# A change to a kernel

A Trainium2 kernel in raw Bass for eight cores. Each change is traced through the code before it is run; then its result is given, and at the end why.

## The inputs

From the reference program:

~~~python
D_MODEL = 1024
BATCH = 16
SEQ = 256
DEPTH = 2
DEC_BATCH = 4
DEC_SEQ = 1024
PAST_LEN = 512
GRID_W = 64
MIX_WIDTH = 1024
MLA_HEADS = 4
NOPE_DIM = 128
ROPE_DIM = 64
V_DIM = 128
QK_DIM = NOPE_DIM + ROPE_DIM
MLA_WIDTH = MLA_HEADS * V_DIM
Q_LORA = 384
KV_LORA = 256
POOL_GROUPS = 4
POOL_GROUP_DIM = 64
POOL_WIDTH = POOL_GROUPS * POOL_GROUP_DIM
POOL_WINDOWS = (2, 4, 8, 16)
CONV_WIDTH = 256
CONV_K = 3
IN_SPLITS = (Q_LORA, KV_LORA, ROPE_DIM, MLA_WIDTH, POOL_WIDTH, POOL_WIDTH,
             CONV_WIDTH, CONV_WIDTH, CONV_WIDTH, CONV_WIDTH)
IN_WIDTH = sum(IN_SPLITS)
ROPE_BASE = 10000.0
AXIS_DIM = ROPE_DIM // 2
Q_BLOCK = 128
ATTN_SCALE = QK_DIM ** -0.5
EPS = 1e-6
def setup_inputs(seed: int = 0) -> dict:
    key = jax.random.key(seed)
    ks = jax.random.split(key, 24)
    f32 = jnp.float32
    nrm = lambda k, s, sc: jax.random.normal(k, s, f32) * sc
    gain = lambda k, s: 1.0 + 0.1 * jax.random.normal(k, s, f32)
    return {
        "x_prompt": nrm(ks[0], (BATCH, SEQ, D_MODEL), 1.0),
        "x_sample": nrm(ks[1], (DEC_BATCH, DEC_SEQ, D_MODEL), 1.0),
        "cache_ckv": nrm(ks[2], (DEC_BATCH, DEPTH, PAST_LEN, KV_LORA), 1.0),
        "cache_krope": nrm(ks[3], (DEC_BATCH, DEPTH, PAST_LEN, ROPE_DIM), 1.0),
        "c": nrm(ks[4], (DEC_BATCH, D_MODEL), 1.0),
        "c_ctx": nrm(ks[5], (D_MODEL,), 1.0),
        "w_mod": nrm(ks[6], (DEPTH, D_MODEL, 3 * D_MODEL), 0.5 * D_MODEL ** -0.5),
        "b_mod": nrm(ks[7], (DEPTH, 3 * D_MODEL), 0.02),
        "g_norm": gain(ks[8], (DEPTH, D_MODEL)),
        "w_in": nrm(ks[9], (DEPTH, D_MODEL, IN_WIDTH), D_MODEL ** -0.5),
        "g_q": gain(ks[10], (DEPTH, Q_LORA)),
        "w_uq": nrm(ks[11], (DEPTH, Q_LORA, MLA_HEADS * QK_DIM), Q_LORA ** -0.5),
        "g_kv": gain(ks[12], (DEPTH, KV_LORA)),
        "w_ukv": nrm(ks[13], (DEPTH, KV_LORA, MLA_HEADS * (NOPE_DIM + V_DIM)), KV_LORA ** -0.5),
        "pool_w": nrm(ks[14], (DEPTH, POOL_GROUPS, POOL_GROUP_DIM, POOL_GROUP_DIM), POOL_GROUP_DIM ** -0.5),
        "pool_s": gain(ks[15], (DEPTH, POOL_WIDTH)),
        "conv_w": nrm(ks[16], (DEPTH, CONV_K, CONV_WIDTH), CONV_K ** -0.5),
        "w_out": nrm(ks[17], (DEPTH, MIX_WIDTH, D_MODEL), MIX_WIDTH ** -0.5),
        "g_final": gain(ks[18], (D_MODEL,)),
    }
~~~

## The kernel

This version passes the check below. Parts that the changes do not touch are left out, as marked.

~~~python
import contextlib
import numpy as np
import concourse.bass as bass
import concourse.mybir as mybir
from concourse.bass_utils import run_bass_kernel_spmd
F32 = mybir.dt.float32
BF = mybir.dt.bfloat16
AF = mybir.ActivationFunctionType
ALU = mybir.AluOpType
D = 1024
T = 1024
NKEY = 1536
DEPTH = 2
IN_W = 2816
ATTN_SCALE = 192 ** -0.5
EPS = 1e-6
BIG = 1.0e30
NU = 32
WIN_LOADS = [
    (0, 512, [("cq", 0, 0), ("cq", 1, 128), ("cq", 2, 256), ("ckv", 0, 384)]),
    (512, 512, [("ckv", 1, 512), ("kr", 0, 640), ("gm", 0, 768), ("gm", 1, 896)]),
    (1024, 512, [("gm", 2, 1024), ("gm", 3, 1152), ("px", 0, 1280)]),
# ... lines 23 to 26 left out
CHUNK = {(kind, idx): (li, col - c0, w) for li, (c0, w, chunks) in enumerate(WIN_LOADS) for kind, idx, col in chunks}
CONST_A = ("cvec", "b_modT", "g_normT")
CONST_B = ("g_qT", "g_kvT", "pool_sT", "conv_wT", "g_finalT", "convfix")
RING_ORDER = {0: (1, 2, 0), 1: (0, 1, 2)}
GATE_ROW = {"gm": 0, "gp": 4, "gc": 6}
W_CONV, W_SQ, W_PX, W_CKV, W_KR, W_RS, W_ROPE, W_ALL = 0, 3088, 5648, 6672, 8720, 9744, 11792, 12816
def win_slot(l, li):
    return RING_ORDER[l][li % 3]
def wout_slot(l, ob):
    return RING_ORDER[l][ob]
def mod_pieces(l):
    if l == 0:
        return [(0, j) for j in range(16, 24)] + [(1, j) for j in range(8)]
    return [(1, j) for j in range(16, 24)]
def all_pieces():
    return [p for l in range(DEPTH) for p in mod_pieces(l)]
OPENING = [("cq", 0, 0), ("cq", 0, 1), ("cq", 1, 0), ("cq", 1, 1), ("cq", 2, 0), ("cq", 2, 1), ("ckv", 0, 0)]
def stage_steps(l):
    if l == 0:
        steps = [("win",) + tile for tile in OPENING]
        steps += [("win",) + tile for tile in (("ckv", 0, 1), ("ckv", 1, 0), ("ckv", 1, 1), ("kr", 0, 0), ("kr", 0, 1))]
    else:
        steps = [("win", "cq", 0, 0), ("xst", 1), ("win", "cq", 1, 0), ("xn", 1)]
        steps += [("win", kind, idx, 0) for kind, idx in (("cq", 2), ("ckv", 0), ("ckv", 1), ("kr", 0))]
        steps += [("win", kind, idx, 1) for kind, idx in (("cq", 0), ("cq", 1), ("cq", 2), ("ckv", 0), ("ckv", 1), ("kr", 0))]
    steps += [("win", "gm", 0, 0), ("win", "gm", 0, 1), ("nq", 0), ("nq", 1), ("nkv", 0), ("nkv", 1), ("norms",)]
    for idx in (1, 2, 3):
        steps += [("win", "gm", idx, 0), ("win", "gm", idx, 1), ("kn", idx - 1, 0)]
    steps += [("px", jp) for jp in range(4)] + [("kn", 3, 0)]
    prep = []
    for i in range(16):
        h, half = i // 4, i // 2 % 2
        prep.append(("qn" if i % 2 == 0 else "qr", h, half))
        if i % 2 == 1:
            prep.append(("kn", i // 4, 1 + i // 2 % 2))
        if i % 4 == 3:
            prep.append(("pool", 0, i // 4))
    conv = []
    n = 0
    for li in (3, 4, 5):
        for kind, idx, _ in WIN_LOADS[li][2]:
            for half in range(2):
                if kind == "cc" and idx == 1 and half == 0:
                    steps += conv
                    conv = []
                steps.append(("win", kind, idx, half))
                if kind == "cb" and half == 1:
                    conv += [("conv", idx, k) for k in range(7)]
                for _ in range(1 + n % 2):
                    if prep:
                        steps.append(prep.pop(0))
                    if conv:
                        steps.append(conv.pop(0))
                n += 1
    late = [("pooly", 0, 0), ("pooly", 0, 1)] + [("pool", 1, g) for g in range(4)] + [("pooly", 1, 0), ("pooly", 1, 1)]
    late = prep + late
    for kt in range(12):
        steps.append(("v", kt))
        if conv:
            steps.append(conv.pop(0))
        if late and kt > 0:
            steps.append(late.pop(0))
    steps += late + conv
    pieces = mod_pieces(l)
    out, n, due = [], 0, 0
    for s in steps:
        out.append(s)
        if s[0] in ("win", "px"):
            n += 1
            if n > (26 if l == 0 else 16):
                due += 6 if l == 0 else 3
            if due >= 8 and pieces:
                due -= 8
                out.append(("mod",) + pieces.pop(0))
    return out + [("mod",) + p for p in pieces]
def unit(u):
    return u // 16, u // 4 % 4, (u // 16) * 4 + u % 4
def pool_terms(j, g):
    terms = [(j, (0 if j == 0 else 4 if j == 7 else 8 if j % 2 == 0 else 12) + g)]
    if j > 0:
        terms.append((j - 1, (24 if (j - 1) in (1, 3, 5) else 16) + g))
    if j < 7:
        terms.append((j + 1, (28 if j in (1, 3, 5) else 20) + g))
    return terms
class Marks:
    def __init__(self, known, sems):
        self.known, self.sems = known, sems
        self.made, self.count, self.passed = {}, {}, {}
    def sig(self, sem, *names, by=1):
        self.count[sem] = self.count.get(sem, 0) + by
        for n in names:
            self.made[n] = (sem, self.count[sem])
        return self.sems[sem] if self.known else self.sems["any"]
    def at(self, eng, *names):
        if not self.known:
            return [(self.sems["any"], 1)]
        best = {}
        for n in names:
            if n is not None:
                sem, v = self.known[n]
                best[sem] = max(best.get(sem, 0), v)
        out = []
        for sem, v in best.items():
            if self.passed.get((eng, sem), 0) < v:
                self.passed[(eng, sem)] = v
                out.append((self.sems[sem], v))
        return out
class Banks:
    def __init__(self):
        self.of, self.held, self.turn = {}, {}, 0
    def take(self, tile, n=8, bank=None):
        if bank is None:
            bank = self.turn % n
            self.turn += 1
        before = self.held.get(bank)
        self.held[bank] = tile
        self.of[tile] = bank
        return bank, (None if before is None else ("free", before))
def build_once(known, names):
    nc = bass.Bass("TRN2", target_bir_lowering=False)
    dr = {}
    def din(name, shape):
        dr[name] = nc.dram_tensor(name, list(shape), F32, kind="ExternalInput").ap()
    def dout(name, shape):
        dr[name] = nc.dram_tensor(name, list(shape), F32, kind="ExternalOutput").ap()
# ... lines 152 to 160 left out
    with contextlib.ExitStack() as stack:
        def sb(name, shape, dt):
            return stack.enter_context(nc.sbuf_tensor(name, list(shape), dt))
# ... lines 164 to 198 left out
        vtok = hT[:, :, :].rearrange("p a b -> p (a b)")[:, 0:6144]
# ... lines 200 to 221 left out
        psS = [stack.enter_context(nc.psum_tensor("psS%d" % i, [128, 1536], F32)) for i in range(2)]
        psO = [stack.enter_context(nc.psum_tensor("psO%d" % i, [128, 512], F32)) for i in range(2)]
        psG = [psS[i][:, c * 512:(c + 1) * 512] for i in range(2) for c in range(3)] + [psO[0][:, :], psO[1][:, :]]
        sems = {n: stack.enter_context(nc.semaphore("s_" + n)) for n in names}
        m = Marks(known, sems)
        sig, at = m.sig, m.at
        banks = Banks()
        def hsl(half):
            return slice(half * 512, (half + 1) * 512)
        block = stack.enter_context(nc.Block())
        @block.tensor
        def _(e):
            def stat(tile, aps, made, n=8):
                b, free = banks.take(tile, n)
                for s, v in at("pe", free, "ones"):
                    e.wait_ge(s, v)
                for i, ap in enumerate(aps):
                    for s, v in at("pe", made[i]):
                        e.wait_ge(s, v)
                    ins = e.matmul(psG[b], ones[:, :], ap, start=(i == 0), stop=(i == len(aps) - 1))
                ins.then_inc(sig("pe_stat", tile), 1)
            def xstat(n, half):
                stat(("st", n, half), [sqx[half][:, c, :] for c in range(8)], [("sq", n, c, half) for c in range(8)])
            def first_stats():
                tiles = [("st", 0, half) for half in range(2)]
                frees = [banks.take(tiles[half], bank=half) for half in range(2)]
                for s, v in at("pe", "ones"):
                    e.wait_ge(s, v)
                for c in range(8):
                    for half in range(2):
                        for s, v in at("pe", ("sq", 0, c, half)):
                            e.wait_ge(s, v)
                        ins = e.matmul(psG[half], ones[:, :], sqx[half][:, c, :], start=(c == 0), stop=(c == 7))
                        if c == 7:
                            ins.then_inc(sig("pe_stat", tiles[half]), 1)
            def first_mod(k):
                tile = ("mod2", k)
                b, free = banks.take(tile, bank=7)
                for s, v in at("pe", free, ("wmod", 0, k), ("wmod", 0, 8 + k), "scb"):
                    e.wait_ge(s, v)
                for part in range(2):
                    for kk in range(8):
                        ins = e.matmul(psG[b][:, part:part + 1], mfirst[2 * k + part][:, kk * 128:(kk + 1) * 128],
                                       scb[:, kk:kk + 1], start=(kk == 0), stop=(kk == 7))
                ins.then_inc(sig("pe_mod", tile), 1)
            def opening():
                first_mod(0)
                first_mod(1)
                for k in range(8):
                    for i, (kind, idx, half) in enumerate(OPENING):
# ... lines 272 to 281 left out
                        if k == 7:
                            ins.then_inc(sig("pe_win", (kind, 0, idx, half), ("win used", 0, li)), 1)
                    if k + 2 < 8:
                        first_mod(k + 2)
                banks.turn = 7
            def late_pieces():
                b, free = banks.take(("late",))
                for s, v in at("pe", free, "scb"):
                    e.wait_ge(s, v)
                for i in range(8):
                    for s, v in at("pe", ("wmod", 1, 8 + i)):
                        e.wait_ge(s, v)
                    for k in range(8):
                        ins = e.matmul(psG[b][:, i:i + 1], mlate[i][:, k * 128:(k + 1) * 128], scb[:, k:k + 1],
                                       start=(k == 0), stop=(k == 7))
                ins.then_inc(sig("pe_mod", ("late",)), 1)
            def mod_piece(piece):
                tile = ("mod",) + piece
                b, free = banks.take(tile)
                slot = mslot[all_pieces().index(piece) % 3]
                for s, v in at("pe", free, ("wmod",) + piece, "scb"):
                    e.wait_ge(s, v)
                for k in range(8):
                    ins = e.matmul(psG[b][:, 0:1], slot[:, k * 128:(k + 1) * 128], scb[:, k:k + 1],
                                   start=(k == 0), stop=(k == 7))
                ins.then_inc(sig("pe_mod", tile), 1)
            def win(l, kind, idx, half):
                li, off, w = CHUNK[kind, idx]
                slot = ring[win_slot(l, li)]
                b, free = banks.take((kind, l, idx, half))
                for s, v in at("pe", free, ("win", l, li)):
                    e.wait_ge(s, v)
                for k in range(8):
                    for s, v in at("pe", ("h", l, k, half)):
                        e.wait_ge(s, v)
                    ins = e.matmul(psG[b], slot[:, k * w + off:k * w + off + 128], hT[:, k, hsl(half)],
                                   start=(k == 0), stop=(k == 7))
                ins.then_inc(sig("pe_win", (kind, l, idx, half), ("win used", l, li)), 1)
            def px(l, jp):
                li, off, w = CHUNK["px", 0]
                slot = ring[win_slot(l, li)]
                b, free = banks.take(("px", l, jp))
                for s, v in at("pe", free, ("win", l, li)):
                    e.wait_ge(s, v)
                for jj in range(2):
                    j = jp * 2 + jj
                    for k in range(8):
                        ins = e.matmul(psG[b][:, jj * 256:(jj + 1) * 256], hT[:, k, j * 128:(j + 1) * 128],
                                       slot[:, k * w + off:k * w + off + 256], start=(k == 0), stop=(k == 7))
                ins.then_inc(sig("pe_win", ("px", l, jp), ("win used", l, li)), 1)
            def small_tile(l, tile):
                kind, name = tile[0], (tile[0], l) + tile[1:]
                b, free = banks.take(name)
                for s, v in at("pe", free):
                    e.wait_ge(s, v)
                if kind == "v":
                    kt = tile[1]
                    for k in range(2):
                        for s, v in at("pe", ("wkv", l), ("ctxc", l) if kt < 4 else ("ckvall", l, k)):
                            e.wait_ge(s, v)
                        ins = e.matmul(psG[b], ckvall[:, k, kt * 128:(kt + 1) * 128], wkv[:, k, 512:1024],
                                       start=(k == 0), stop=(k == 1))
                elif kind == "pool":
                    _, jh, g = tile
                    for s, v in at("pe", "poolconst", ("px out", l, 2 if jh == 0 else 3)):
                        e.wait_ge(s, v)
                    for jj in range(4):
                        j = jh * 4 + jj
                        terms = pool_terms(j, g)
                        for ti, (i, blk) in enumerate(terms):
                            ins = e.matmul(psG[b][0:64, jj * 128:(jj + 1) * 128],
                                           pxtok[:, i * 256 + g * 64:i * 256 + g * 64 + 64], poolA[:, blk, :],
                                           start=(ti == 0), stop=(ti == len(terms) - 1))
                elif kind == "pooly":
                    _, half, c = tile
                    for gg in range(2):
                        g = 2 * c + gg
                        for s, v in at("pe", ("pooled", l, half, g)):
                            e.wait_ge(s, v)
                        ins = e.matmul(psG[b], pwpad[l][64:128, g, :], pooledT[:, g, :], start=(gg == 0), stop=(gg == 1))
                elif kind == "kn":
                    _, h, kb = tile
                    for k in range(2):
                        for s, v in at("pe", ("wkv", l), ("ctxc", l) if kb == 0 else ("ckvall", l, k)):
                            e.wait_ge(s, v)
                        ins = e.matmul(psG[b], wkv[:, k, h * 128:(h + 1) * 128], ckvall[:, k, kb * 512:(kb + 1) * 512],
                                       start=(k == 0), stop=(k == 1))
                else:
                    _, h, half = tile
                    c0 = h * 128 if kind == "qn" else 512 + h * 128
                    for k in range(3):
                        for s, v in at("pe", ("wq", l), ("cqn", l, k)):
                            e.wait_ge(s, v)
                        ins = e.matmul(psG[b], wq[:, k, c0:c0 + 128], sqs[:, k, hsl(half)], start=(k == 0), stop=(k == 2))
                ins.then_inc(sig("pe_small", name), 1)
# ... lines 377 to 397 left out
            def scores(l, u):
                _, h, t = unit(u)
                for c in range(3):
                    b, free = banks.take(("S", l, u, c), bank=3 * (u % 2) + c)
                    for s, v in at("pe", free, ("kn out", l, h, c), ("qn out", l, h, t // 4)):
                        e.wait_ge(s, v)
                    e.matmul(psG[b], qnT[h][:, t * 128:(t + 1) * 128], knT[h][:, c * 512:(c + 1) * 512],
                             start=True, stop=False)
                    for s, v in at("pe", ("ctxk", l) if c == 0 else ("kr bf", l, c - 1), "poolconst",
                                   ("qr out", l, h, t // 4)):
                        e.wait_ge(s, v)
                    ins = e.matmul(psG[b], qrT[h][0:68, t * 128:(t + 1) * 128], krall[0:68, c * 512:(c + 1) * 512],
                                   start=False, stop=True)
                ins.then_inc(sig("pe_s", ("S", l, u)), 1)
            def spread(l, p):
                b, free = banks.take(("O", l, p), bank=6 + p % 2)
                for s, v in at("pe", free, ("rlo", l, p), "poolconst"):
                    e.wait_ge(s, v)
                for t in range(2):
                    c = (2 * p + t) % 4
                    out = psG[b][:, 256 + t * 128:256 + (t + 1) * 128]
                    e.matmul(out, rhi[:, c:c + 1].broadcast_to([128, 128]), ident[:, :], start=True, stop=False)
                    ins = e.matmul(out, rlo[:, c:c + 1].broadcast_to([128, 128]), ident[:, :], start=False, stop=True)
                ins.then_inc(sig("pe_r", ("R", l, p)), 1)
            def values(l, p):
                _, h, _ = unit(2 * p)
                for kt in range(12):
                    for s, v in at("pe", ("v out", l, kt), ("PT", l, 2 * p), ("PT", l, 2 * p + 1), ("recT", l, p)):
                        e.wait_ge(s, v)
                    ins = e.matmul(psG[6 + p % 2][:, 0:256], vtok[:, kt * 512 + h * 128:kt * 512 + (h + 1) * 128],
                                   probT[p % 3][:, kt, :], start=(kt == 0), stop=(kt == 11))
                ins.then_inc(sig("pe_o", ("Ofull", l, p)), 1)
            def wout(l, half, oc, n):
                ob, mm = oc // 4, oc % 4
                slot = ring[wout_slot(l, ob)]
                b, free = banks.take(("wo", l, oc, half), n)
                for s, v in at("pe", free, ("wout", l, ob)):
                    e.wait_ge(s, v)
                for k in range(8):
                    for s, v in at("pe", ("mix", l, k, half)):
                        e.wait_ge(s, v)
                    ins = e.matmul(psG[b], slot[:, k * 512 + mm * 128:k * 512 + (mm + 1) * 128], mixT[:, k, hsl(half)],
                                   start=(k == 0), stop=(k == 7))
                ins.then_inc(sig("pe_out", ("wo", l, oc, half)), 1)
            def attention(l):
                for s in range(NU):
                    scores(l, s)
                    if s >= 6 and s % 2 == 0:
                        values(l, (s - 6) // 2)
                    if s >= 5 and s % 2 == 1:
                        spread(l, (s - 5) // 2)
                wout(l, 0, 0, 6)
                values(l, 13)
                spread(l, 14)
                wout(l, 0, 1, 6)
                wout(l, 0, 2, 6)
                values(l, 14)
                spread(l, 15)
                wout(l, 0, 3, 6)
                wout(l, 0, 4, 6)
                wout(l, 0, 5, 6)
                values(l, 15)
                wout(l, 0, 6, 6)
                wout(l, 0, 7, 6)
                for oc in range(8):
                    wout(l, 1, oc, 8)
                    if oc == 1 and l + 1 < DEPTH:
                        late_pieces()
                    if oc == 2:
                        xstat(l + 1, 0)
# ... lines 468 to 474 left out
        def _(e):
            def rstd(tile, half, nfeat, out, name, free=None):
                b = banks.of[tile]
                for s, v in at("act", tile, "eps", free):
                    e.wait_ge(s, v)
                e.activation(out=out[:, hsl(half)], in_=psG[b], func=AF.Ln, scale=1.0 / nfeat,
                             bias=epsT[:, 0:1]).then_inc(sig("a_rs", ("free", tile), ("ln", name, half)), 1)
                for s, v in at("act", ("ln", name, half)):
                    e.wait_ge(s, v)
                e.activation(out=out[:, hsl(half)], in_=out[:, hsl(half)], func=AF.Exp,
                             scale=-0.5).then_inc(sig("a_rs", ("rs", name, half)), 1)
            def square(n, c, half):
                for s, v in at("act", ("x", c) if n == 0 else ("res", n - 1, c, half),
                               None if n == 0 else ("PT", n - 1, NU - 1) if half == 0 else ("wo", n - 1, 7, 0)):
                    e.wait_ge(s, v)
                e.activation(out=sqx[half][:, c, :], in_=xT[:, c, hsl(half)],
                             func=AF.Square).then_inc(sig("a_sq", ("sq", n, c, half)), 1)
            def gain(c):
                for s, v in at("act", ("sq", DEPTH, c, 1)):
                    e.wait_ge(s, v)
                e.activation(out=xT[:, c, hsl(1)], in_=xT[:, c, hsl(1)], func=AF.Identity,
                             scale=small["g_finalT"][:, c:c + 1]).then_inc(sig("a_gain", ("gain", c)), 1)
            def modulate(l, c, half):
                for s, v in at("act", ("xn", l, c, half), ("gs", l), ("modT", l, c), ("Ofull", l - 1, 15),
                               ("PT", l - 1, 29)):
                    e.wait_ge(s, v)
                e.activation(out=hT[:, c, hsl(half)], in_=xnb[c % 4], func=AF.Identity, scale=gs[:, l, c:c + 1],
                             bias=modT[:, l, c:c + 1]).then_inc(sig("a_h", ("h", l, c, half)), 1)
            def stage(l):
                for step in stage_steps(l):
                    if step[0] == "win":
                        _, kind, idx, half = step
                        tile = (kind, l, idx, half)
                        if kind == "cq":
                            for s, v in at("act", ("cq out", l, idx, half), ("st", l, 0), ("PT", l - 1, NU - 1) if l else None):
                                e.wait_ge(s, v)
                            e.activation(out=sqs[:, idx, hsl(half)], in_=cqT[idx][:, hsl(half)],
                                         func=AF.Square).then_inc(sig("a_win", ("cqsq", l, idx, half)), 1)
                        elif kind == "ckv":
                            for s, v in at("act", ("ckv out", l, idx, half)):
                                e.wait_ge(s, v)
                            e.activation(out=sqs[:, 3 + idx, hsl(half)], in_=ckvT[:, idx, hsl(half)],
                                         func=AF.Square).then_inc(sig("a_win", ("ckvsq", l, idx, half)), 1)
                        elif kind in GATE_ROW:
                            row = GATE_ROW[kind] + idx
                            for s, v in at("act", tile, ("st", l, 1), ("wo", l - 1, 7, 1) if l else None):
                                e.wait_ge(s, v)
                            e.activation(out=mixT[:, row, hsl(half)], in_=psG[banks.of[tile]],
                                         func=AF.Silu).then_inc(sig("a_win", ("free", tile), ("gate", l, row, half)), 1)
                        elif kind == "cc":
                            for s, v in at("act", tile, ("cqn", l, 2), ("conv", l, 0) if idx else None):
                                e.wait_ge(s, v)
                            e.activation(out=acc[:, hsl(half)], in_=psG[banks.of[tile]],
                                         func=AF.Copy).then_inc(sig("a_win", ("free", tile), ("cc out", l, idx, half)), 1)
                    elif step[0] == "nq":
                        rstd(("nq", l, step[1]), step[1], 384, rs[1], ("q", l), ("Ofull", l - 1, 14) if l else None)
                    elif step[0] == "nkv":
                        rstd(("nkv", l, step[1]), step[1], 256, rs[0], ("kv", l), ("xn", l, 7, 1))
                    elif step[0] == "kn":
                        _, h, kb = step
                        name = ("kn", l, h, kb)
                        for s, v in at("act", name, ("S", l - 1, NU - 1) if l else None):
                            e.wait_ge(s, v)
                        e.activation(out=knT[h][:, kb * 512:(kb + 1) * 512], in_=psG[banks.of[name]],
                                     func=AF.Copy).then_inc(sig("a_kn", ("free", name), ("kn out", l, h, kb)), 1)
                    elif step[0] == "v" and step[1] % 2 == 1:
                        kt = step[1]
                        name = ("v", l, kt)
                        for s, v in at("act", name, ("win used", l, 5)):
                            e.wait_ge(s, v)
                        e.activation(out=vtok[:, kt * 512:(kt + 1) * 512], in_=psG[banks.of[name]],
                                     func=AF.Copy).then_inc(sig("a_v", ("free", name), ("v out", l, kt)), 1)
            def exps(l, u):
                for s, v in at("act", ("Sc", l, u), ("PT", l, u - 5) if u > 4 else ("win used", l, 5),
                               ("rec", l, (u - 4) // 2) if u > 3 else ("rec", l - 1, 15) if l else None,
                               ("pool", l, 1, 3), ("qr", l, 3, 1), ("st", l, 0)):
                    e.wait_ge(s, v)
                e.activation(out=prob[u % 5], in_=ssb[u % 2], func=AF.Exp, scale=-1.0, bias=lowest[:, u % 4:u % 4 + 1],
                             accum_out=sums[:, u % 4:u % 4 + 1]).then_inc(sig("a_exp", ("exp", l, u)), 1)
            def reciprocals(l, p):
                for s, v in at("act", ("R", l, p), ("gateR", l, p - 2) if p > 1 else ("qr out", l, 3, 1)):
                    e.wait_ge(s, v)
                e.activation(out=recT[p % 2], in_=psG[6 + p % 2][:, 256:512],
                             func=AF.Copy).then_inc(sig("a_r", ("recT", l, p)), 1)
            def attention(l):
                for u in range(NU):
                    exps(l, u)
                    if u >= 3 and u % 2 == 1 and u < NU - 1:
                        reciprocals(l, (u - 3) // 2)
                reciprocals(l, 14)
                for c in range(2):
                    square(l + 1, c, 0)
                reciprocals(l, 15)
                for c in range(2, 8):
                    square(l + 1, c, 0)
                rstd(("st", l + 1, 0), 0, D, rs[0], ("x", l + 1), ("Ofull", l, 14))
                for c in range(8):
                    square(l + 1, c, 1)
                    if l + 1 < DEPTH and c > 3:
                        modulate(l + 1, 2 * c - 8, 0)
                        modulate(l + 1, 2 * c - 7, 0)
                    if l + 1 == DEPTH and c < 7:
                        gain(c)
                rstd(("st", l + 1, 1), 1, D, rs[0], ("x", l + 1))
                if l + 1 < DEPTH:
                    for c in range(8):
                        modulate(l + 1, c, 1)
            for s, v in at("act", "const A"):
                e.wait_ge(s, v)
            e.activation(out=scb[:], in_=small["cvec"][:], func=AF.Silu).then_inc(sig("a_scb", "scb"), 1)
            for s, v in at("act", "eps"):
                e.wait_ge(s, v)
            e.activation(out=warm[:], in_=epsT[:], func=AF.Ln).then_inc(sig("a_scb"), 1)
            for c in range(8):
                square(0, c, 0)
# ... lines 590 to 600 left out
        def _(e):
            roped = []
            def first_mod(k):
                name = ("mod2", k)
                for s, v in at("dve", name, "const A"):
                    e.wait_ge(s, v)
                e.tensor_tensor(out=modT[:, 0, k:16:8], in0=psG[7][:, 0:2], in1=small["b_modT"][:, 0, k:16:8],
                                op=ALU.add).then_inc(sig("d_mod", ("free", name), ("modT", 0, k)), 1)
                for s, v in at("dve", ("modT", 0, k)):
                    e.wait_ge(s, v)
                e.scalar_tensor_tensor(out=gs[:, 0, k:k + 1], in0=modT[:, 0, 8 + k:9 + k], scalar=1.0,
                                       in1=small["g_normT"][:, 0, k:k + 1], op0=ALU.add,
                                       op1=ALU.mult).then_inc(sig("d_mod", ("gs", 0, k)), 1)
            def late_pieces():
                for s, v in at("dve", ("late",)):
                    e.wait_ge(s, v)
                e.tensor_tensor(out=modT[:, 1, 8:16], in0=psG[banks.of["late",]][:, 0:8], in1=small["b_modT"][:, 1, 8:16],
                                op=ALU.add).then_inc(sig("d_mod", ("free", ("late",)), ("modT", 1, 15)), 1)
                scales(1)
            def mod_piece(piece):
                l, j = piece
                name = ("mod", l, j)
                for s, v in at("dve", name):
                    e.wait_ge(s, v)
                e.tensor_tensor(out=modT[:, l, j:j + 1], in0=psG[banks.of[name]][:, 0:1], in1=small["b_modT"][:, l, j:j + 1],
                                op=ALU.add).then_inc(sig("d_mod", ("free", name), ("modT", l, j)), 1)
            def scales(l):
                for s, v in at("dve", ("modT", l, 15)):
                    e.wait_ge(s, v)
                e.scalar_tensor_tensor(out=gs[:, l, :], in0=modT[:, l, 8:16], scalar=1.0, in1=small["g_normT"][:, l, :],
                                       op0=ALU.add, op1=ALU.mult).then_inc(sig("d_mod", ("gs", l)), 1)
# ... lines 632 to 643 left out
            def win(l, kind, idx, half):
# ... lines 645 to 650 left out
                if kind == "cq":
                    for s, v in at("dve", ("exp", l - 1, NU - 1) if l else None):
                        e.wait_ge(s, v)
                    e.tensor_copy(out=cqT[idx][:, hsl(half)], in_=ps).then_inc(
                        sig("d_win", ("free", tile), ("cq out", l, idx, half)), 1)
                elif kind == "ckv":
                    for s, v in at("dve", ("h", l, 7, 1) if l else None):
                        e.wait_ge(s, v)
                    e.tensor_copy(out=ckvT[:, idx, hsl(half)], in_=ps).then_inc(
                        sig("d_win", ("free", tile), ("ckv out", l, idx, half)), 1)
                elif kind == "kr":
# ... lines 662 to 668 left out
                elif kind == "cb":
                    for s, v in at("dve", ("cqn", l, 2), ("conv", l, 0) if idx else None):
                        e.wait_ge(s, v)
                    e.tensor_copy(out=cbT[:, hsl(half)], in_=ps).then_inc(
                        sig("d_win", ("free", tile), ("cb out", l, idx, half)), 1)
                elif kind == "ch":
# ... lines 675 to 678 left out
            def norms(l):
# ... lines 680 to 691 left out
                for i in range(2):
# ... lines 693 to 699 left out
                    e.tensor_copy(out=ckvall[:, i, 512:NKEY], in_=ckvT[:, i, :]).then_inc(
                        sig("d_norm", ("ckvall", l, i)), 1)
            def conv(l, i, k):
                cw = small["conv_wT"]
                done = ("conv", l, i)
                for s, v in at("dve", done + (k - 1,) if k else ("z", l, i, 1), "nwb"):
                    e.wait_ge(s, v)
# ... lines 707 to 715 left out
                                                 op0=ALU.mult, op1=ALU.add)
                elif k == 3:
                    ins = e.scalar_tensor_tensor(out=acc[:, 256:1024:256], in0=zT[:, 256:1024:256],
                                                 scalar=nwb[:, l, i, 0:1], in1=acc[:, 256:1024:256], op0=ALU.mult,
                                                 op1=ALU.add)
                else:
                    ins = e.scalar_tensor_tensor(out=acc[:, 255:1023:256], in0=zT[:, 257:1025:256],
                                                 scalar=nwb[:, l, i, 1:2], in1=acc[:, 255:1023:256], op0=ALU.mult,
                                                 op1=ALU.add)
                ins.then_inc(sig("d_conv", done + (k,)), 1)
            def small_tile(l, tile):
                kind, name = tile[0], (tile[0], l) + tile[1:]
                if kind == "kn" or (kind == "v" and tile[1] % 2 == 1):
                    return
                ps = psG[banks.of[name]]
                for s, v in at("dve", name):
                    e.wait_ge(s, v)
                if kind == "v":
                    kt = tile[1]
                    for s, v in at("dve", ("win used", l, 5)):
                        e.wait_ge(s, v)
                    e.tensor_copy(out=vtok[:, kt * 512:(kt + 1) * 512], in_=ps).then_inc(
                        sig("d_small", ("free", name), ("v out", l, kt)), 1)
                elif kind == "pool":
                    _, jh, g = tile
                    for s, v in at("dve", ("pooly", l, 0, g // 2) if jh else ("Ofull", l - 1, 15) if l else None):
                        e.wait_ge(s, v)
                    e.tensor_copy(out=pooledT[:, g, :], in_=ps[0:64, :]).then_inc(
                        sig("d_small", ("free", name), ("pooled", l, jh, g)), 1)
                elif kind == "pooly":
                    _, half, c = tile
                    for s, v in at("dve", ("gate", l, 4 + c, half)):
                        e.wait_ge(s, v)
                    e.scalar_tensor_tensor(out=mixT[:, 4 + c, hsl(half)], in0=ps, scalar=small["pool_sT"][:, l, c:c + 1],
                                           in1=mixT[:, 4 + c, hsl(half)], op0=ALU.mult, op1=ALU.mult).then_inc(
                        sig("d_small", ("free", name), ("mix", l, 4 + c, half)), 1)
                elif kind == "qn":
                    _, h, half = tile
                    for s, v in at("dve", ("S", l - 1, NU - 1) if l else None):
                        e.wait_ge(s, v)
                    e.tensor_copy(out=qnT[h][:, hsl(half)], in_=ps).then_inc(
                        sig("d_small", ("free", name), ("qn out", l, h, half)), 1)
                else:
                    _, h, half = tile
                    for s, v in at("dve", ("S", l - 1, NU - 1) if l else None):
                        e.wait_ge(s, v)
                    rope(name, half, qrT[h][0:64, hsl(half)], ("qr out", l, h, half))
            def xn(l, c, half):
                for s, v in at("dve", ("rs", ("x", l), half), ("Ofull", l - 1, 15),
                               ("h", l, c - 4, half) if c > 3 else ("h", l, c + 4, 0) if half else None):
                    e.wait_ge(s, v)
                e.tensor_tensor(out=xnb[c % 4], in0=xT[:, c, hsl(half)], in1=rs[0][:, hsl(half)],
                                op=ALU.mult).then_inc(sig("d_xn", ("xn", l, c, half)), 1)
            def stage(l):
                for step in stage_steps(l):
                    if step[0] == "win":
                        win(l, *step[1:])
                    elif step[0] == "px":
# ... lines 774 to 776 left out
                        e.tensor_copy(out=pxtok[:, jp * 512:(jp + 1) * 512],
                                      in_=psG[banks.of[("px", l, jp)]]).then_inc(
                            sig("d_win", ("free", ("px", l, jp)), ("px out", l, jp)), 1)
                    elif step[0] == "xn":
                        for c in range(8):
                            xn(l, c, 1)
                    elif step[0] == "norms":
                        norms(l)
                    elif step[0] == "conv" and step[2] < 5:
                        conv(l, *step[1:])
                    elif step[0] == "mod":
                        mod_piece(step[1:])
                    elif step[0] in ("v", "pool", "pooly", "kn", "qn", "qr"):
                        small_tile(l, step)
            def scores_out(l, u):
                for s, v in at("dve", ("S", l, u), ("exp", l, u - 2) if u > 1 else ("conv", l, 1),
                               ("conv", l, 0)):
                    e.wait_ge(s, v)
                e.tensor_scalar(out=ssb[u % 2], in0=psS[u % 2][:, :], scalar1=1.0, scalar2=None, op0=ALU.mult,
                                op1=ALU.min, accum_out=lowest[:, u % 4:u % 4 + 1]).then_inc(
                    sig("d_sc", ("Sc", l, u), *[("free", ("S", l, u, c)) for c in range(3)]), 1)
            def reciprocal(l, p):
                c = (2 * p) % 4
                for s, v in at("dve", ("exp", l, 2 * p + 1), ("rlo", l, p - 2) if p > 1 else ("rlo", l - 1, p + 14) if l else None):
                    e.wait_ge(s, v)
                e.reciprocal(out=rec[:, c:c + 2], in_=sums[:, c:c + 2]).then_inc(sig("d_rec", ("rec", l, p)), 1)
            def finish(l, p):
                half, h, t = unit(2 * p)
                cols = slice(t * 128, t * 128 + 256)
                made = [("mix", l, h, half)] if p % 2 else []
                for s, v in at("dve", ("Ofull", l, p), ("gateR", l, p)):
                    e.wait_ge(s, v)
                e.tensor_tensor(out=mixT[:, h, cols], in0=psG[6 + p % 2][:, 0:256], in1=gateR[p % 2],
                                op=ALU.mult).then_inc(sig("d_fin", ("free", ("O", l, p)), *made), 1)
            def residual(l, half, oc):
                name = ("wo", l, oc, half)
                for s, v in at("dve", name, ("modT", l, 16 + oc)):
                    e.wait_ge(s, v)
                e.scalar_tensor_tensor(out=xT[:, oc, hsl(half)], in0=psG[banks.of[name]],
                                       scalar=modT[:, l, 16 + oc:17 + oc], in1=xT[:, oc, hsl(half)],
                                       op0=ALU.mult, op1=ALU.add).then_inc(
                    sig("d_res", ("free", name), ("res", l, oc, half)), 1)
            def final(c, half):
                for s, v in at("dve", ("rs", ("x", DEPTH), half), ("sq", DEPTH, c, half)):
                    e.wait_ge(s, v)
                e.scalar_tensor_tensor(out=xT[:, c, hsl(half)], in0=xT[:, c, hsl(half)],
                                       scalar=small["g_finalT"][:, c:c + 1], in1=rs[0][:, hsl(half)], op0=ALU.mult,
                                       op1=ALU.mult).then_inc(sig("d_y", ("y", c, half)), 1)
            def attention(l):
                for u in range(NU):
                    scores_out(l, u)
                    if u > 2 and u % 2 == 1:
                        reciprocal(l, (u - 3) // 2)
                    if u >= 6 and u % 2 == 0:
                        finish(l, (u - 6) // 2)
                reciprocal(l, 15)
                residual(l, 0, 0)
                finish(l, 13)
                residual(l, 0, 1)
                residual(l, 0, 2)
                finish(l, 14)
                for oc in (3, 4, 5):
                    residual(l, 0, oc)
                finish(l, 15)
                residual(l, 0, 6)
                residual(l, 0, 7)
                for oc in range(8):
                    residual(l, 1, oc)
                    if oc == 1 and l + 1 < DEPTH:
                        late_pieces()
                    if oc > 3:
                        for c in (2 * oc - 8, 2 * oc - 7):
                            if l + 1 < DEPTH:
                                xn(l + 1, c, 0)
                            else:
                                final(c, 0)
# ... lines 853 to 893 left out
        def _(e):
            pieces = all_pieces()
            def first_mod(k):
                for part in range(2):
                    e.dma_start(out=mfirst[2 * k + part], in_=dr["w_mod"][0, 8 * part + k]).then_inc(
                        sig("mfirst%d" % k, ("wmod", 0, 8 * part + k), by=16), 16)
            def late_pieces(a, b):
                for s, v in at("pool", ("exp", 0, NU - 1), ("mod",) + pieces[15]):
                    e.wait_ge(s, v)
                for i in range(a, b):
                    e.dma_start(out=mlate[i], in_=dr["w_mod"][1, 8 + i]).then_inc(
                        sig("mlate%d" % i, ("wmod", 1, 8 + i), by=16), 16)
            def load_piece(i):
                if i >= len(pieces):
                    return
                l, j = pieces[i]
                for s, v in at("pool", ("mod",) + pieces[i - 3] if i > 2 else None, ("late",) if l > 0 and j > 15 else None):
                    e.wait_ge(s, v)
                e.dma_start(out=mslot[i % 3][:, :], in_=dr["w_mod"][l, j]).then_inc(
                    sig("mslot%d" % (i % 3), ("wmod", l, j), by=16), 16)
            def load_win(l, li, before):
                c0, w, _ = WIN_LOADS[li]
                slot = win_slot(l, li)
                for s, v in at("pool", before):
                    e.wait_ge(s, v)
                e.dma_start(out=ring[slot][:, 0:8 * w], in_=dr["w_in"][l][:, 8 * c0:8 * (c0 + w)]).then_inc(
                    sig("ring%d" % slot, ("win", l, li), by=16), 16)
            def load_wout(l, ob):
                slot = wout_slot(l, ob)
                for s, v in at("pool", ("win used", l, 3 + ob)):
                    e.wait_ge(s, v)
                e.dma_start(out=ring[slot][:, :], in_=dr["w_out"][l, ob]).then_inc(
                    sig("ring%d" % slot, ("wout", l, ob), by=16), 16)
            def load_kv(l):
                for s, v in at("pool", ("v", l - 1, 11) if l else None):
                    e.wait_ge(s, v)
                e.dma_start(out=wkv[:, :, :].rearrange("p k n -> p (k n)"), in_=dr["w_ukv"][l]).then_inc(
                    sig("wkv", ("wkv", l), by=16), 16)
                for k in range(2):
                    e.dma_start(out=ckvall[:, k, 0:512], in_=dr["ctx_ckvT"][l, k * 128:(k + 1) * 128, :]).then_inc(
                        sig("ctxc%d" % l, ("ctxc", l), by=16), 16)
            def load_q(l):
                for s, v in at("pool", ("qr", l - 1, 3, 1) if l else None):
                    e.wait_ge(s, v)
                e.dma_start(out=wq[:, :, :].rearrange("p k n -> p (k n)"), in_=dr["w_uq"][l]).then_inc(
                    sig("wq", ("wq", l), by=16), 16)
            def load_kr(l):
                for s, v in at("pool", ("S", l - 1, NU - 1) if l else None):
                    e.wait_ge(s, v)
                e.dma_start(out=krall[0:64, 0:512], in_=dr["ctx_krT"][l, :, :]).then_inc(
                    sig("ctxk%d" % l, ("ctxk", l), by=16), 16)
# ... lines 945 to 956 left out
            def split(l, p):
                c = (2 * p) % 4
                for s, v in at("pool", ("rec", l, p), ("R", l, p - 2) if p > 1 else ("R", l - 1, p + 14) if l else None):
                    e.wait_ge(s, v)
                e.tensor_copy(out=rhi[:, c:c + 2], in_=rec[:, c:c + 2]).then_inc(sig("p_r", ("rhi", l, p)), 1)
                for s, v in at("pool", ("rhi", l, p)):
                    e.wait_ge(s, v)
                e.tensor_tensor(out=rlo[:, c:c + 2], in0=rec[:, c:c + 2], in1=rhi[:, c:c + 2],
                                op=ALU.subtract).then_inc(sig("p_r", ("rlo", l, p)), 1)
            def gates(l, p):
                half, h, t = unit(2 * p)
                for s, v in at("pool", ("recT", l, p), ("gate", l, h, half),
                               ("free", ("O", l, p - 2)) if p > 1 else ("qr out", l, 3, 1)):
                    e.wait_ge(s, v)
                e.tensor_tensor(out=gateR[p % 2], in0=recT[p % 2], in1=mixT[:, h, t * 128:t * 128 + 256],
                                op=ALU.mult).then_inc(sig("p_g", ("gateR", l, p)), 1)
            def conv_gates(l, i):
                for s, v in at("pool", ("conv", l, i, 4), ("cb out", l, i, 0), ("cb out", l, i, 1)):
                    e.wait_ge(s, v)
                e.tensor_tensor(out=acc, in0=acc, in1=cbT, op=ALU.mult).then_inc(sig("p_conv", ("conv", l, i, 5)), 1)
                for s, v in at("pool", ("conv", l, i, 5), ("gate", l, 6 + i, 0), ("gate", l, 6 + i, 1)):
                    e.wait_ge(s, v)
                e.tensor_tensor(out=mixT[:, 6 + i, :], in0=acc, in1=mixT[:, 6 + i, :], op=ALU.mult).then_inc(
                    sig("p_conv", ("conv", l, i), ("mix", l, 6 + i, 0), ("mix", l, 6 + i, 1)), 1)
# ... lines 981 to 1083 left out
def build_program():
    _, m = build_once({}, ["any"])
    nc, _ = build_once(dict(m.made), sorted(m.count))
    return nc
POOL_WINDOWS = (2, 4, 8, 16)
def _pool_blocks(seq_len):
    L = seq_len
    blocks = np.zeros((32, 128, 128), np.float32)
    for g, w in enumerate(POOL_WINDOWS):
        A = np.zeros((1024, 1024), np.float32)
# ... lines 1094 to 1108 left out
def _rope_tables(L, identity):
# ... lines 1110 to 1112 left out
    else:
        rows = L // 64
        row = np.repeat(np.arange(rows), 64).astype(np.float64)
        col = np.tile(np.arange(64), rows).astype(np.float64)
# ... lines 1117 to 1125 left out
def _win_columns():
    cut = lambda a, n: list(range(a, a + n))
    cols = cut(0, 704) + cut(672, 32) + cut(640, 32) + cut(704, 768) + cut(2496, 256)
    cols += cut(1984, 128) + cut(2240, 128) + cut(1728, 128) + cut(1472, 256)
    return cols + cut(2112, 128) + cut(2368, 128) + cut(1856, 128)
def _uq_columns():
    cols = [h * 192 + i for h in range(4) for i in range(128)]
    for h in range(4):
        r = h * 192 + 128
        cols += list(range(r, r + 64)) + list(range(r + 32, r + 64)) + list(range(r, r + 32))
    return cols
def _by_partition(w):
    n, rows, c = w.shape
    return np.ascontiguousarray(w.reshape(n, rows // 128, 128, c).transpose(0, 2, 1, 3).reshape(n, 128, -1))
_NC_CACHE = {}
def make_in_maps(x_prompt, x_sample, cache_ckv, cache_krope, c, c_ctx, w_mod, b_mod, g_norm, w_in,
# ... lines 1142 to 1146 left out
    def pvec(v):
        v = np.asarray(v)
        lead = v.shape[:-1]
        C = v.shape[-1] // 128
        return np.ascontiguousarray(np.moveaxis(v.reshape(lead + (C, 128)), -1, 0))
# ... lines 1152 to 1199 left out
def kernel(**inputs):
    in_maps = make_in_maps(**inputs)
    if "nc" not in _NC_CACHE:
        _NC_CACHE["nc"] = build_program()
    nc = _NC_CACHE["nc"]
    res = run_bass_kernel_spmd(nc, in_maps, core_ids=list(range(8)))
    return assemble(res.results)
# ... lines 1207 to 1223 left out
~~~

## The check

Each version is built for the chip and then run in the instruction-level simulator with its race detector on. The run must end, and the outputs must be finite and agree with the reference within bounds. A version can fail by a data race, a semaphore race, a deadlock, NaN or inf, wrong values, a read of memory that it has not written, or a refusal by the build. The simulator fills memory that was never written with NaN and refuses most reads of bytes that still belong to an earlier tile.

## Change 1, to the kernel above

~~~diff
--- before.py
+++ after.py
@@ -80,13 +80,11 @@
                 n += 1
     late = [("pooly", 0, 0), ("pooly", 0, 1)] + [("pool", 1, g) for g in range(4)] + [("pooly", 1, 0), ("pooly", 1, 1)]
     late = prep + late
-    for kt in range(12):
-        steps.append(("v", kt))
+    while late or conv:
         if conv:
             steps.append(conv.pop(0))
-        if late and kt > 0:
+        if late:
             steps.append(late.pop(0))
-    steps += late + conv
     pieces = mod_pieces(l)
     out, n, due = [], 0, 0
     for s in steps:
@@ -329,9 +327,9 @@
                         ins = e.matmul(psG[b][:, jj * 256:(jj + 1) * 256], hT[:, k, j * 128:(j + 1) * 128],
                                        slot[:, k * w + off:k * w + off + 256], start=(k == 0), stop=(k == 7))
                 ins.then_inc(sig("pe_win", ("px", l, jp), ("win used", l, li)), 1)
-            def small_tile(l, tile):
+            def small_tile(l, tile, bank=None):
                 kind, name = tile[0], (tile[0], l) + tile[1:]
-                b, free = banks.take(name)
+                b, free = banks.take(name, bank=bank)
                 for s, v in at("pe", free):
                     e.wait_ge(s, v)
                 if kind == "v":
@@ -442,6 +440,9 @@
             def attention(l):
                 for s in range(NU):
                     scores(l, s)
+                    if s < 6:
+                        for kt in (2 * s, 2 * s + 1):
+                            small_tile(l, ("v", kt), bank=6 + kt % 2)
                     if s >= 6 and s % 2 == 0:
                         values(l, (s - 6) // 2)
                     if s >= 5 and s % 2 == 1:
@@ -537,13 +538,12 @@
                             e.wait_ge(s, v)
                         e.activation(out=knT[h][:, kb * 512:(kb + 1) * 512], in_=psG[banks.of[name]],
                                      func=AF.Copy).then_inc(sig("a_kn", ("free", name), ("kn out", l, h, kb)), 1)
-                    elif step[0] == "v" and step[1] % 2 == 1:
-                        kt = step[1]
-                        name = ("v", l, kt)
-                        for s, v in at("act", name, ("win used", l, 5)):
-                            e.wait_ge(s, v)
-                        e.activation(out=vtok[:, kt * 512:(kt + 1) * 512], in_=psG[banks.of[name]],
-                                     func=AF.Copy).then_inc(sig("a_v", ("free", name), ("v out", l, kt)), 1)
+            def value(l, kt):
+                name = ("v", l, kt)
+                for s, v in at("act", name, ("win used", l, 5)):
+                    e.wait_ge(s, v)
+                e.activation(out=vtok[:, kt * 512:(kt + 1) * 512], in_=psG[banks.of[name]],
+                             func=AF.Copy).then_inc(sig("a_v", ("free", name), ("v out", l, kt)), 1)
             def exps(l, u):
                 for s, v in at("act", ("Sc", l, u), ("PT", l, u - 5) if u > 4 else ("win used", l, 5),
                                ("rec", l, (u - 4) // 2) if u > 3 else ("rec", l - 1, 15) if l else None,
@@ -558,6 +558,8 @@
                              func=AF.Copy).then_inc(sig("a_r", ("recT", l, p)), 1)
             def attention(l):
                 for u in range(NU):
+                    if u < 6:
+                        value(l, 2 * u)
                     exps(l, u)
                     if u >= 3 and u % 2 == 1 and u < NU - 1:
                         reciprocals(l, (u - 3) // 2)
@@ -725,18 +727,12 @@
                 ins.then_inc(sig("d_conv", done + (k,)), 1)
             def small_tile(l, tile):
                 kind, name = tile[0], (tile[0], l) + tile[1:]
-                if kind == "kn" or (kind == "v" and tile[1] % 2 == 1):
+                if kind == "kn":
                     return
                 ps = psG[banks.of[name]]
                 for s, v in at("dve", name):
                     e.wait_ge(s, v)
-                if kind == "v":
-                    kt = tile[1]
-                    for s, v in at("dve", ("win used", l, 5)):
-                        e.wait_ge(s, v)
-                    e.tensor_copy(out=vtok[:, kt * 512:(kt + 1) * 512], in_=ps).then_inc(
-                        sig("d_small", ("free", name), ("v out", l, kt)), 1)
-                elif kind == "pool":
+                if kind == "pool":
                     _, jh, g = tile
                     for s, v in at("dve", ("pooly", l, 0, g // 2) if jh else ("Ofull", l - 1, 15) if l else None):
                         e.wait_ge(s, v)
@@ -788,6 +784,12 @@
                         mod_piece(step[1:])
                     elif step[0] in ("v", "pool", "pooly", "kn", "qn", "qr"):
                         small_tile(l, step)
+            def value(l, kt):
+                name = ("v", l, kt)
+                for s, v in at("dve", name, ("win used", l, 5)):
+                    e.wait_ge(s, v)
+                e.tensor_copy(out=vtok[:, kt * 512:(kt + 1) * 512], in_=psG[banks.of[name]]).then_inc(
+                    sig("d_small", ("free", name), ("v out", l, kt)), 1)
             def scores_out(l, u):
                 for s, v in at("dve", ("S", l, u), ("exp", l, u - 2) if u > 1 else ("conv", l, 1),
                                ("conv", l, 0)):
@@ -825,6 +827,8 @@
             def attention(l):
                 for u in range(NU):
                     scores_out(l, u)
+                    if u < 6:
+                        value(l, 2 * u + 1)
                     if u > 2 and u % 2 == 1:
                         reciprocal(l, (u - 3) // 2)
                     if u >= 6 and u % 2 == 0:
~~~

### Trace

1. The diff, hunk by hunk.
- `stage_steps`: the twelve `("v", kt)` steps leave; `late` and `conv` are drained alternately by `while late or conv`.
- PE `small_tile`: gains `bank=None`, passed to `banks.take`.
- PE `attention`: for `s < 6`, tiles v(2s) and v(2s+1) follow `scores(l, s)`, in banks 6 and 7.
- ACT `stage`: the odd v copy leaves; a new `value(l, kt)` writes `vtok` on semaphore `a_v`.
- ACT `attention`: `value(l, 2 * u)` before `exps(l, u)` for `u < 6`.
- DVE `small_tile`: the even v copy leaves.
- DVE `value` is added on semaphore `d_small`.
- DVE `attention`: `value(l, 2 * u + 1)` after `scores_out(l, u)` for `u < 6`.

2. Does the new draining loop lose or reorder steps? Each trip pops from `conv` if any, then from `late` if any, and stops when both are empty. Relative order inside each list is unchanged. PE pool(1,g) follows pooly(0,0) and pooly(0,1), and DVE's wait `("pooly", l, 0, g // 2)` names a tile that PE issues earlier. Every `win` and `px` step still precedes the drain, so the `mod` counter `n` sees the same steps. This closes.

3. Are the operands of v legal and written? The matmul reads `ckvall` and `wkv` behind `("wkv", l)` and `("ctxc", l)` or `("ckvall", l, k)`. The output is `psG[6]` or `psG[7]`, 512 fp32 columns, which is one 2 KiB bank. ACT and DVE copy it from PSUM to `vtok` in SBUF. Legal.

4. Is `vtok` overwritten while still in use as `hT`? `vtok` is a view of `hT`, and both `value` functions keep `("win used", l, 5)`, the wait that the removed blocks held. `px` reads `hT` too, but all its steps precede the load-5 wins in PE order, and the Trainium skill's TensorE page states that matmuls start and complete in program order. The next layer's write, `modulate`, waits `("Ofull", l - 1, 15)`, whose values matmuls read `vtok` before. Closed.

5. Which engine frees which bank? `bank=6 + kt % 2` puts even kt in bank 6 and odd kt in bank 7. ACT copies even kt (`value(l, 2 * u)`) and DVE odd kt. So the chain on bank 6 is v0, v2, v4, v6, v8, v10, each take waiting for the free signal of the one before, which ACT raises on `a_v`. On bank 7 the chain is v1 to v11, freed by DVE. The first takes wait for whatever stage tile was last held there. No two v tiles can overlap in a bank, so there is no collision here.

6. Does the new PE order make progress on the first trips? PE: S0, v0, v1, S1, v2 (needs free v0), v3 (free v1), S2 (needs free S0).
ACT: value(0), exps(0), value(2), exps(1), value(4), exps(2), and so on.
DVE: scores_out(0), value(1), scores_out(1), value(3), scores_out(2) after exp 0, and so on.
v4 needs free v2, and ACT reaches value(2) after exps(0), which needs only Sc 0 from DVE. These trips run.

7. Middle trip, s = 3 and s = 4. At s = 3 PE issues S3, v6 (needs free v4, ACT u = 2) and v7 (needs free v5, DVE u = 2). At s = 4 it issues S4, v8 (needs free v6, ACT u = 3) and v9 (needs free v7, DVE u = 3). On ACT at u = 3 the order is value(6), exps(3), then the next call, because `if u >= 3 and u % 2 == 1 and u < NU - 1` is true for 3: `reciprocals(l, (u - 3) // 2)`, which is `reciprocals(l, 0)`. Value(6) comes before it, so v8 can be issued.

8. What does `reciprocals(l, 0)` wait for? `at("act", ("R", l, p), ...)` with p = 0. `("R", l, 0)` is made only by the last matmul of `spread(l, 0)`, on `pe_r`. PE calls `spread(l, (s - 5) // 2)` when `s >= 5 and s % 2 == 1`, so `spread(l, 0)` stands at s = 5, after `scores(l, 5)` and, with the change, after v10 and v11.

9. Can PE reach `spread(l, 0)` while ACT stands in `reciprocals(l, 0)`? S5 uses banks 3 to 5 and needs free S3, which scores_out(3) raises after exp 1; that is available. Next is v10: `banks.take(name, bank=6)` returns `("free", ("v", l, 8))`. That mark is made by ACT's `value(l, 8)`, called at u = 4 before `exps(l, 4)`. ACT cannot get to u = 4 until `reciprocals(l, 0)` finishes at u = 3.

10. The cycle, for l = 0: ACT at u = 3 waits for R(0); R(0) is issued by PE after v10; v10's `wait_ge` needs the free signal of v8; that signal comes from ACT's value(8) at u = 4. Could a lower count on `a_v` satisfy the wait? The copies 0, 2, 4, 6, 8 are the first five increments on `a_v`, so v10 waits for 5 and ACT has made 4. Could ACT issue value(8) early? The instructions are written in order on ACT, and the Trainium skill's PSUM page states that the ScalarE queue is strict FIFO. The Pool and SP queues do not raise `a_v`. Nothing closes the suspicion.

11. A second edge of the same kind stands behind it: `spread(l, 0)` takes bank 6, so it needs the free signal of v10, raised by ACT's value(10) at u = 5, also after `reciprocals(l, 0)`.

12. Was the loop absent earlier? Before the change PE at s = 5 needed only free S3, the free signal of a stage tile in bank 6, and `rlo` of p = 0. `rlo` follows rec(0) on DVE, which needs exp 1. ACT was free to stand at u = 3 until R(0) came. The new edge comes from the inserted v tiles.

13. Remaining places. DVE's `value(9)` at u = 4 is reachable, so bank 7 alone would not stall. The Pool order of `load_kv(1)`, which waits for `("v", 0, 11)`, lies in left-out lines and is not needed. The semaphore counts come from `build_once` and change consistently, with `a_v` raised by ACT only and `d_small` by DVE only, so no mixed increments appear.

14. Weighing: no data race or wrong operand was found. The wait cycle between ACT and PE in layer 0 is certain on every schedule, as it involves two in-order queues and one fixed count. No output is written before it, as far as the printed lines show. The forecast is a hang: ACT held at `reciprocals(0, 0)`, PE held at v10.

Verdict before the run: it deadlocks (chance of passing: 2 in 100).

### Result

The version deadlocked.

~~~text
DeadlockException: Deadlock detected!
simulate(): machine quiescent with 5 timeline(s) still parked — deadlock:
  Core 0: ACT waits for PE, PE waits for ACT.
  Core 0: ACT is stuck at I-3627 (EventSemaphore, just before kernel.py:557): s_pe_r (Sem162) is 0 and must be >= 1. PE I-1151 (Matmult, kernel.py:418) would add 1, but comes 11 instructions after I-1140, where PE is stuck; 31 more instructions would add to it.
  Core 0: PE is stuck at I-1140 (EventSemaphore, just before kernel.py:340): s_a_v (Sem108) is 4 and must be >= 5. ACT I-3631 (Activation, kernel.py:545) would add 1, but comes 4 instructions after I-3627, where ACT is stuck; 7 more instructions would add to it.
  Core 0: SP is stuck at I-5683 (EventSemaphore, just before kernel.py:1077): s_a_exp (Sem100) is 4 and must be >= 5. ACT I-3634 (Activation, kernel.py:552) would add 1, but comes 7 instructions after I-3627, where ACT is stuck; 59 more instructions would add to it.
  Core 0: DVE is stuck at I-4536 (EventSemaphore, just before kernel.py:791): s_pe_small (Sem164) is 50 and must be >= 52. PE I-1142 (Matmult, kernel.py:340) would add 1, but comes 2 instructions after I-1140, where PE is stuck; 53 more instructions would add to it.
  Core 0: PL is stuck at I-5326 (EventSemaphore, just before kernel.py:934): s_pe_small (Sem164) is 50 and must be >= 52. PE I-1142 (Matmult, kernel.py:340) would add 1, but comes 2 instructions after I-1140, where PE is stuck; 53 more instructions would add to it.
~~~

## Trying a fix

Steps 8 to 11 found it: ACT waits s_pe_r 0 of 1 at kernel.py:557, R(0,0), and PE waits s_a_v 4 of 5 at v10, for v8's copy. Step 11's second edge also requires ACT's value(10) ahead of `reciprocals(l, 0)`, so all v copies must precede u = 3.

~~~diff
--- before.py
+++ after.py
@@ -441,6 +441,6 @@
                 for s in range(NU):
                     scores(l, s)
-                    if s < 6:
-                        for kt in (2 * s, 2 * s + 1):
+                    if s < 3:
+                        for kt in range(4 * s, 4 * s + 4):
                             small_tile(l, ("v", kt), bank=6 + kt % 2)
                     if s >= 6 and s % 2 == 0:
@@ -559,6 +559,7 @@
             def attention(l):
                 for u in range(NU):
-                    if u < 6:
-                        value(l, 2 * u)
+                    if u < 3:
+                        value(l, 4 * u)
+                        value(l, 4 * u + 2)
                     exps(l, u)
                     if u >= 3 and u % 2 == 1 and u < NU - 1:
@@ -828,6 +829,7 @@
                 for u in range(NU):
                     scores_out(l, u)
-                    if u < 6:
-                        value(l, 2 * u + 1)
+                    if u < 3:
+                        value(l, 4 * u + 1)
+                        value(l, 4 * u + 3)
                     if u > 2 and u % 2 == 1:
                         reciprocal(l, (u - 3) // 2)
~~~

ACT and DVE finish all twelve copies by u = 2. v10 needs value(8), behind exps(1); v11 needs value(9), behind scores_out(2), which needs only exp 0. `spread(l, 0)` at s = 5 then finds v10 freed. Banks and parities stay. The remaining risk is a left-out SP or Pool wait, or a buffer alias that relied on v preceding scores; `load_kv` waiting only for v11 speaks against an alias. Chance of passing: 88 in 100.

The patched version passed the check.

The run confirms that no wait cycle is left and that no alias showed in the simulator; it was not run on a chip. The patch cures the fault, but the v tiles share three trips with the scores instead of six. "must precede u = 3" is too strict: ACT's v10 copy need only precede `reciprocals(l, 0)`, at the end of u = 3, and DVE's v11 copy is not needed for `spread(l, 0)`. "needs only exp 0" leaves out `("S", l, 2)` and `("conv", l, 0)`, the second of which `scores_out(l, 0)` has already waited for. The alias remark guessed at left-out lines: `load_kv` waits for v11 before it rewrites `wkv` and `ckvall`, which the v matmuls read, and this shows nothing about other buffers.

## Why change 1 failed

An in-order engine must not wait for something that its partner issues only after needing a later signal from that same engine. The Trainium skill's PSUM page gives strict FIFO for ScalarE, and its TensorE page gives program order for matmuls. Before the change the twelve v tiles were stage steps, issued and copied before `attention`, so `spread(l, 0)` depended on no later ACT copy.

On a chip. It would hang there too by the same order of waits (not run).

The trace in hindsight. The forecast was right. Steps 8 to 10 decided it and hold. DVE's wait in the message fits value(11), so value(9) had passed, as step 13 said.

Step 11's second edge, `spread(l, 0)` needing free v10 from u = 5, was never reached. The patched version removes it as well: bank 6 last holds v10, which ACT frees at u = 2, before `reciprocals(l, 0)`. Step 14's "No output is written before it" rests on left-out lines.

To carry over. When tiles are moved into a loop where two in-order engines already signal each other, write out both engines' order per trip and check that each bank's freeing copy comes before any wait on something the producer issues after the tile needing that bank.
